# A change to a kernel

A Trainium2 kernel in Tile. Each change is traced through the code before it is run; then its result is given, and at the end why.

## The inputs

From the reference program:

~~~python
D_MODEL = 1024
BATCH = 1
SEQ = 512
DEPTH = 2
N_MIXERS = 2
HEAD_SIZE = 64
N_HEADS = D_MODEL // HEAD_SIZE
DECAY_LORA = max(32, int(round(D_MODEL ** 0.5 * 1.8 / 32)) * 32)
AAA_LORA = max(32, int(round(D_MODEL ** 0.5 * 1.8 / 32)) * 32)
GATE_LORA = max(32, int(round(D_MODEL ** 0.8 * 0.6 / 32)) * 32)
D_FF = int(round(8 * D_MODEL / 3 / 256)) * 256
CONV_WIDTH = 31
N_RWKV = (DEPTH + 1) // 2
N_CONV = DEPTH // 2
RMS_EPS = 1e-6
LN_EPS = 1e-5
GN_EPS = 64e-5
L2_EPS = 1e-12
kernel_name = 'hybrid_rwkv7_conformer_macaron'
_first_inputs = setup_inputs
_narrow_inputs = setup_inputs
~~~

The reference program's inputs, by name, type and shape:

~~~text
x: float32 [1, 512, 1024]
norm_gains: float32 [2, 3, 1024]
ffn_w_gate: float32 [2, 2, 1024, 2816]
ffn_w_up: float32 [2, 2, 1024, 2816]
ffn_w_down: float32 [2, 2, 2816, 1024]
rwkv_mu: float32 [1, 6, 1024]
rwkv_w_rkv: float32 [1, 3, 1024, 1024]
rwkv_w0: float32 [1, 1024]
rwkv_w1: float32 [1, 1024, 64]
rwkv_w2: float32 [1, 64, 1024]
rwkv_a0: float32 [1, 1024]
rwkv_a1: float32 [1, 1024, 64]
rwkv_a2: float32 [1, 64, 1024]
rwkv_g1: float32 [1, 1024, 160]
rwkv_g2: float32 [1, 160, 1024]
rwkv_k_k: float32 [1, 1024]
rwkv_k_a: float32 [1, 1024]
rwkv_r_k: float32 [1, 16, 64]
rwkv_ln_gain: float32 [1, 1024]
rwkv_ln_bias: float32 [1, 1024]
rwkv_w_out: float32 [1, 1024, 1024]
conv_w_in: float32 [1, 1024, 2048]
conv_b_in: float32 [1, 2048]
conv_dw: float32 [1, 31, 1024]
conv_dw_b: float32 [1, 1024]
conv_ln_gain: float32 [1, 1024]
conv_ln_bias: float32 [1, 1024]
conv_w_out: float32 [1, 1024, 1024]
conv_b_out: float32 [1, 1024]
final_norm: float32 [1024]
~~~

## The kernel

This version passes the check below. Parts that the changes do not touch are left out, as marked.

~~~python
import heapq
import math
from contextlib import ExitStack
import numpy as np
import concourse.bass as bass
import concourse.bacc as bacc
import concourse.tile as tile
from concourse import mybir
from concourse.bass_utils import run_bass_kernel_spmd
F32 = mybir.dt.float32
F32R = mybir.dt.float32r
I32 = mybir.dt.int32
AF = mybir.ActivationFunctionType
ALU = mybir.AluOpType
P = 128
T = 512
D = 1024
NB = D // P
F = 2816
FB = F // P
GRP = 11
WT = 8
CH = 64
NC = T // CH
TB = T // P
H = T // 2
HB = TB // 2
GL = 80
CW = 31
RMS_EPS = 1e-6
LN_EPS = 1e-5
GN_EPS = 64e-5
L2_EPS = 1e-12
DEC = math.exp(-0.5)
SLOT = 520
NSLOT = 76
WB = 2
YW = 6
LOOK = 60
AHEAD = 3
VECS = ["g0", "g1", "g2", "g3", "g4", "g5", "fin",
        "mu0", "mu1", "mu2", "mu3", "mu4", "mu5",
        "w0", "a0", "kk", "ka", "rk", "lng", "lnb",
        "cba", "cbg", "dwb", "clg", "clb", "cbo"]
VIX = {n: i for i, n in enumerate(VECS)}
LEVELS = [16, 32]
TAPS = [(22, 9)] * 4 + [(12, 7)] * 4
HJ = 11
DEFER = 600
DKIND = ("v", "w")
WG = [(0, 8)]
ORDER = """K(0,1,2,3)+X("lora")+X("mr")+W2(0,1)+R(0,1)+A(0)+W2(2,3)+R(2,3)+A(1)
+K(4,5)+W2(4,5)+R(4,5)+K(6,7)+W2(6,7)+R(6,7)+X("g1")+X("mv")+V(0,1)
+B(0)+V(2,3)+A(2)+B(1)+V(4,5)+A(3)+B(2)+V(6,7)+A(4)+B(3)+A(5)+W(0,(0,8))+X("prep",1,0)
+B(4)+F(2)+A(6)+B(5)+F(2)+A(7)+B(6)+F(2)+B(7)""".replace("\n", "")
def cols(h):
    return slice(0, T) if h == 2 else slice(h * H, h * H + H)
def program():
    def gu(f, js, h=2):
        return [("gu", f, j, h) for j in js]
    def dn(f, js, last, h=2):
        return [("dn", f, tuple(js), m, h, last) for m in range(NB)]
    def ffn(f, j0=0):
        g = GRP if j0 < GRP else FB
        out = gu(f, range(j0, g)) + dn(f, range(g), g == FB)
        if g < FB:
            out += gu(f, range(g, FB)) + dn(f, range(g, FB), True)
        return out
    fill = gu(1, range(HJ), 0)
    K = lambda *ps: [("k", p) for p in ps]
    R = lambda *ps: [("r", p) for p in ps]
    V = lambda *ps: [("v", p) for p in ps]
    W2 = lambda *ps: [("w2", p) for p in ps]
    A = lambda u: [("a", u)]
    B = lambda u: [("b", u)]
    W = lambda h, g: [("w", h, m, g) for m in range(NB)]
    F = lambda n: [fill.pop(0) for _ in range(min(n, len(fill)))]
    out = [("prep", 0, 2)] + ffn(0) + [("rwkv",)]
    out += eval(ORDER, {}, dict(K=K, R=R, V=V, W2=W2, A=A, B=B, W=W, F=F, X=lambda *s: [s]))
    out += fill
    out += [("w", 1, m, g) for g in WG for m in range(NB)] + [("prep", 1, 2)] + gu(1, range(HJ), 1) + ffn(1, HJ)
    out += [("prep", 2, 2)] + ffn(2)
    out += [("conv",), ("prep", 3, 2)] + ffn(3)
    return out
PROG = program()
def constants():
    i = np.arange(CH)
    s, t = i[:, None], i[None, :]
    two = lambda m: np.concatenate([m, m], 0).astype(np.float32)
    parts = {}
    parts["ones"] = np.ones((P, P), np.float32)
    parts["ident"] = np.eye(P, dtype=np.float32)
    parts["bones"] = np.kron(np.eye(2), np.ones((CH, CH))).astype(np.float32)
    for h in range(2):
        e = np.zeros((2, 1))
        e[h] = 1
        parts[f"id{h}"] = np.kron(e, np.eye(CH))
        parts[f"cen{h}"] = np.kron(e, np.eye(CH) - 1.0 / CH)
    strict, incl = (t > s), (t >= s)
    parts["gm"] = two(np.concatenate([strict, incl], 1))
    parts["id16"] = np.broadcast_to(np.eye(16).reshape(1, 256), (P, 256)).astype(np.float32)
    for b in LEVELS:
        parts[f"m{b}"] = two((s // (2 * b) == t // (2 * b)) & (s // b > t // b))
    parts["reset"] = np.broadcast_to((np.arange(T) % CH != 0), (P, T)).astype(np.float32)
    parts["sel"] = np.kron(np.eye(2), np.ones((CH, 1))).astype(np.float32)
    offs, o = {}, 0
    for k, v in parts.items():
        offs[k] = (o, o + v.shape[1])
        o += v.shape[1]
    return offs, np.concatenate(list(parts.values()), 1).astype(np.float32)
COFF, CARR = constants()
class Op:
    __slots__ = ("i", "engs", "meth", "args", "kw", "touch", "cost", "need", "succ", "ready",
                 "end", "eng", "aset", "rows", "bulk", "key")
SIGSET = {"Sigmoid": 1, "Tanh": 2, "Exp": 3, "Silu": 4}
class Sched:
    LAT = 0.2
    WINDOW = 1500
    TICK = 10.24 / 3
    WARM = 3072
    SMALL = 350
    MARG = 1.25
    def __init__(self, tc):
        self.tc = tc
        self.nc = tc.nc
        self.ops = []
        self.extra = []
        self.defer = 0
        self.hist = {}
        self.cap = {}
        self.tiles = {}
        self.vector = _Rec(self, "vector")
        self.scalar = _Rec(self, "scalar")
        self.gpsimd = _Rec(self, "gpsimd")
        self.tensor = _Rec(self, "tensor")
        self.sync = _Rec(self, "sync")
        self.both = _Rec(self, "vector", "gpsimd")
        self.copier = _Rec(self, "scalar", "vector")
    def tile(self, pool, shape, dtype, name, tag, bufs):
        t = pool.tile(shape, dtype, name=name, tag=tag, bufs=bufs)
        self.cap[tag] = bufs
        self.tiles[t.tensor.name] = tag
        return t
    @staticmethod
    def box(ap):
        dims = [tuple(d) for d in ap.ap]
        off = ap.offset
        name = ap.tensor.name
        if ap.space == bass.MemoryType.DRAM:
            return name, 0, 1, off, off + sum((n - 1) * s for s, n in dims) + 1
        ps, pn = dims[0]
        p0 = off // ps if ps else 0
        f0 = off - p0 * ps
        if ap.space == bass.MemoryType.PSUM:
            return name, p0, p0 + pn, 0, T
        return name, p0, p0 + pn, f0, f0 + sum((n - 1) * s for s, n in dims[1:]) + 1
    def after(self, eng, ap, n=1):
        self.extra.append([eng, ap, n])
    def add(self, engs, meth, args, kw):
        op = Op()
        op.i = len(self.ops)
        op.engs, op.meth, op.args, op.kw = engs, meth, args, kw
        op.need, op.succ, op.ready, op.end, op.eng = 0, [], 0.0, None, None
        op.aset, op.rows, op.bulk = None, 0.0, False
        op.key = (op.i + (self.defer if engs[0] == "tensor" else 0), op.i)
        aps = [a for a in args if isinstance(a, bass.AP)]
        aps += [a for a in kw.values() if isinstance(a, bass.AP)]
        n = 1
        for s, c in tuple(aps[0].ap)[1:]:
            n *= c
        if engs[0] == "tensor":
            op.bulk = args[1].dtype == F32R
            op.rows = n * (1 if op.bulk or meth == "transpose" else 2) * args[1].ap[0][1] / P
        op.cost = {e: self.price(e, meth, args, kw, aps, n) for e in engs}
        if meth == "activation":
# ... lines 176 to 178 left out
        for k, ap in enumerate(aps):
# ... lines 180 to 185 left out
            for e in h:
                o, w, a0, a1, b0, b1 = e
                if a0 < p1 and p0 < a1 and b0 < f1 and f0 < b1:
                    if (w or wr) and o is not op:
                        deps.add(o.i)
                    if wr and p0 <= a0 and a1 <= p1 and f0 <= b0 and b1 <= f1:
                        continue
                keep.append(e)
            keep.append((op, wr, p0, p1, f0, f1))
            self.hist[name] = keep
        for x in self.extra:
            if x[0] != engs[0]:
                continue
            x[2] -= 1
            name, p0, p1, f0, f1 = self.box(x[1])
            for o, w, a0, a1, b0, b1 in self.hist[name]:
                if w and a0 < p1 and p0 < a1 and b0 < f1 and f0 < b1 and o is not op:
                    deps.add(o.i)
        self.extra = [x for x in self.extra if x[2]]
        for d in deps:
            self.ops[d].succ.append(op)
        op.need = len(deps)
        self.ops.append(op)
    @staticmethod
    def lag(a, b):
        if b == "tensor":
            return 0.0 if a == "tensor" else 0.26
        if a == "tensor":
            return 0.2
        return 0.1 if a == b == "gpsimd" else 0.14
    def price(self, e, meth, args, kw, aps, n):
        if meth == "dma_start":
            op_n = n * aps[0].ap[0][1] * 4
            return op_n / 320e3 if e == "sync" else (4.4 if aps[0].space == bass.MemoryType.DRAM else 2.9 if op_n < 1e5 else 4.2)
        if e == "tensor":
            lhs = args[1]
            k, m = lhs.ap[0][1], lhs.ap[1][1]
            if lhs.dtype == F32R:
                return max(0.107, n * 0.4219e-3)
            if meth == "transpose":
                return 0.109
            full = max(0.2, n * 1.676e-3)
            return full if m > 64 else max(0.08, n * 0.95e-3)
        psum = any(a.space == bass.MemoryType.PSUM for a in aps)
        if e == "vector":
            if meth == "tensor_scalar" and not psum:
                return 0.115 + n * 0.9e-3 if n >= CH else 0.08
            fast = meth == "tensor_copy" and not psum
            ptr = sum(1 for a in aps[1:] if a.ap[0][1] >= CH and a.ap[1][1] == 1 and len(a.ap) == 2)
            return (66 + n * (0.5 if fast else 1.0)) / 960 + (0.06 if ptr and n >= CH else 0)
        if e == "scalar":
            ptr = sum(1 for a in aps[2:])
# ... lines 238 to 242 left out
        if meth == "tensor_scalar":
            return 0.14 + n * 5.2e-3
        return 0.11 + n * (2.23e-3 if len([a for a in aps if a.ap[1:]]) > 2 else 1.1e-3)
    def order(self):
        ops = self.ops
        users = {}
        for op in ops:
            for t in op.touch:
                users.setdefault(t, []).append(op.i)
        left = {t: len(u) for t, u in users.items()}
        ev = {}
        for t, u in users.items():
            ev.setdefault(self.tiles[t], []).append((u[0], 1, t))
            ev[self.tiles[t]].append((u[-1], -1, t))
        for l in ev.values():
            l.sort(key=lambda v: (v[0], -v[1]))
        evpos = {g: 0 for g in ev}
        live, free_at = {g: 0 for g in ev}, {g: [0.0] * self.cap[g] for g in ev}
        state = {t: 0 for t in users}
        win, act, warm = 0, 0.0, False
        clock = {"vector": 0.0, "scalar": 0.0, "gpsimd": 0.0, "tensor": 0.0, "sync": 0.0}
        dma = [0.0]
        aset = [None]
        ready = {e: [] for e in clock}
        ready["bulk"] = []
        done = [False] * len(ops)
        front = 0
        for op in ops:
            if op.need == 0:
                for e in op.engs:
                    heapq.heappush(ready[e], op.key)
        out = []
        def fits(op):
            new = {}
            for t in op.touch:
                if state[t] == 0:
                    new.setdefault(self.tiles[t], []).append(t)
            when = 0.0
            for g, ts in new.items():
                k = live[g] + len(ts)
                if k > self.cap[g]:
                    return None
                when = max(when, sorted(free_at[g])[len(ts) - 1])
                if op.i == front:
                    continue
                cnt = k
                l = ev[g]
                j = evpos[g]
                while j < len(l) and (l[j][0] < front and state[l[j][2]] == 2):
                    j += 1
                evpos[g] = j
                skip = set(ts)
                while j < len(l) and l[j][0] < op.i:
                    i, d, t = l[j]
                    j += 1
                    if t in skip:
                        continue
                    if d > 0:
                        if state[t] == 0:
                            cnt += 1
                            if cnt > self.cap[g]:
                                return None
                    elif state[t] != 2:
                        cnt -= 1
            return when
        total = len(ops)
        while len(out) < total:
            best = None
            for e, h in ready.items():
                if e == "bulk":
                    continue
                tmp, cand, n = [], None, 0
                while h and n < LOOK:
                    k = heapq.heappop(h)
                    i = k[1]
                    if done[i]:
                        continue
                    tmp.append(k)
                    n += 1
                    op = ops[i]
                    if i > front + self.WINDOW:
                        continue
                    if len(op.engs) > 1:
                        o = [x for x in op.engs if x != e][0]
                        if max(clock[o], op.ready) + op.cost[o] < max(clock[e], op.ready) + op.cost[e]:
                            continue
                    w = fits(op)
                    if w is None:
                        continue
                    st = max(clock[e], op.ready, w)
                    if cand is None or st < cand[0] - 1e-9:
                        cand = (st, i)
                    if st <= clock[e] + 1e-9:
                        break
                for k in tmp:
                    heapq.heappush(h, k)
                if cand and (best is None or cand < best[:2]):
                    best = (cand[0], cand[1], e)
            if best is None:
                f = ops[front]
                raise RuntimeError(f"cannot place {f.meth} {f.touch} {live} {f.need} {[t for t in state if state[t] == 1]}")
            st, i, e = best
            op = ops[i]
            if e == "tensor" and not op.bulk and st <= clock[e] + 0.3:
                rest = (win + 1) * self.TICK - st
                low = 0 < rest and act + self.SMALL * rest < self.WARM * self.MARG
                h = ready["bulk"]
                while low and h:
                    kj = heapq.heappop(h)
                    j = kj[1]
                    if done[j]:
                        continue
                    o = ops[j]
                    w = fits(o)
                    if w is not None and max(o.ready, w) <= st + 0.05:
                        st = max(clock[e], o.ready, w)
                        i, op = j, o
                    else:
                        heapq.heappush(h, kj)
                    break
            c = op.cost[e]
            if e == "tensor":
                while st >= (win + 1) * self.TICK:
                    warm, act, win = act >= self.WARM, 0.0, win + 1
                c *= 1 if warm else 2
                rest = (win + 1) * self.TICK - st
                f = min(1.0, rest / c)
                act += f * op.rows
                if f < 1:
                    warm, act, win = act >= self.WARM, (1 - f) * op.rows, win + 1
            if op.meth == "dma_start":
                clock[e] = st + (0.06 if e == "sync" else 0.09)
                if e == "sync":
                    dma[0] = max(dma[0], st) + c
                    op.end = dma[0] + 2.3
                else:
                    op.end = st + c
            else:
                if op.aset and op.aset != aset[0]:
                    if not (op.aset == 2 and aset[0]):
                        c += 1.3
                        aset[0] = op.aset
                op.end = st + c
                clock[e] = op.end
            op.eng = e
            done[i] = True
            out.append(op)
            while front < total and done[front]:
                front += 1
            for t in op.touch:
                g = self.tiles[t]
                if state[t] == 0:
                    state[t] = 1
                    live[g] += 1
                    free_at[g].remove(min(free_at[g]))
                left[t] -= 1
                if left[t] == 0:
                    state[t] = 2
                    live[g] -= 1
                    free_at[g].append(op.end + self.LAT)
            for s in op.succ:
                s.need -= 1
                s.ready = max(s.ready, op.end + self.lag(e, s.engs[0]))
                if s.need == 0:
                    for x in s.engs:
                        heapq.heappush(ready[x], s.key)
                    if s.bulk:
                        heapq.heappush(ready["bulk"], s.key)
        self.span = max(clock.values())
        return out
    def emit(self):
        for op in self.order():
            m = op.meth
            eng = getattr(self.nc, op.eng)
            if m == "copy":
                m = "copy" if op.eng == "scalar" else "tensor_copy"
            self.tc.keep_in_program_order(getattr(eng, m)(*op.args, **op.kw))
class _Rec:
    def __init__(self, s, *engs):
        self.s, self.engs = s, engs
    def __getattr__(self, meth):
        return lambda *a, **k: self.s.add(self.engs, meth, a, k)
class Net:
    def __init__(self, ctx, tc, xT, wst, cvec, cst, dwv, outT):
        self.tc = tc
        self.s = Sched(tc)
        self.nc = nc = self.s
        self.wst = wst
        self.outT = outT
        self.dwv = dwv
        ep = ctx.enter_context
        self.cp = ep(tc.tile_pool(name="cp", bufs=1))
        self.wp = ep(tc.tile_pool(name="wp", bufs=WB))
        self.sp = ep(tc.tile_pool(name="sp", bufs=NSLOT))
        self.ms = ep(tc.tile_pool(name="ms", bufs=2))
        self.ps = ep(tc.tile_pool(name="ps", bufs=6, space=bass.MemoryType.PSUM))
        self.dp = ep(tc.tile_pool(name="dp", bufs=1, space=bass.MemoryType.DRAM))
        self.vec = self.cp.tile([P, len(VECS), NB], F32, name="vec")
        nc.sync.dma_start(self.vec, cvec)
        self.x = []
        for b in range(NB):
            t = self.slot(f"x{b}")
            nc.sync.dma_start(t, xT[:, b])
            self.x.append(t)
        self.cst = self.cp.tile([P, cst.shape[1]], F32, name="cst")
        nc.sync.dma_start(self.cst, cst)
        self.wtiles = {}
        self.wnext = 0
        self.wpos = 0
        self.leng = nc.vector
        self.cnt = 0
        self.sq, self.rs, self.fs = {}, {}, {}
    def c(self, name):
        a, b = COFF[name]
        return self.cst[:, a:b]
    def slot(self, name, dt=F32, n=T):
        t = self.s.tile(self.sp, [P, SLOT], dt, name, "s", NSLOT)
        return t[:, :n]
    def v(self, name, b):
        return self.vec[:, VIX[name], b:b + 1]
    def psum(self, name):
        return self.s.tile(self.ps, [P, T], F32, name, "b", 6)
    def wfetch(self):
        i = self.wnext
        nc = self.nc
        self.wnext += 1
        raw = self.s.tile(self.wp, [P, WT, P], F32, f"wr{i}", "wr", 3)
        nc.sync.dma_start(raw, self.wst[i])
        h = self.s.tile(self.wp, [P, WT, P], F32R, f"wh{i}", "wh", WB)
        l = self.s.tile(self.wp, [P, WT, P], F32R, f"wl{i}", "wl", WB)
        nc.scalar.copy(h, raw)
        self.leng.tensor_tensor(l, raw, h.bitcast(F32), ALU.subtract)
        self.wtiles[i] = (h, l)
    def wblk(self):
        i, j = divmod(self.wpos, WT)
        self.wpos += 1
        while self.wnext <= i + 1 and self.wnext < self.wst.shape[0]:
            self.wfetch()
        h, l = self.wtiles[i]
        return h[:, j, :], l[:, j, :]
    def mmw(self, ps, wh, wl, xh, xl, start, stop):
        mm = self.nc.tensor.matmul
        mm(ps, wh, xh, start=start, stop=False)
        mm(ps, wh, xl, start=False, stop=False)
        mm(ps, wl, xh, start=False, stop=stop)
    def mm3(self, ps, xh, xl, start, stop):
        wh, wl = self.wblk()
        self.mmw(ps, wh, wl, xh, xl, start, stop)
    def proj(self, ps, acts):
        n = len(acts)
        for kb in range(n):
            self.mm3(ps, *acts[kb], kb == 0, kb == n - 1)
    def split(self, src, name, eng=None, out=None):
        nc = self.nc
        h, l = out or (self.slot(name + "h", F32R), self.slot(name + "l", F32R))
        nc.scalar.copy(h, src)
        (eng or nc.vector).tensor_tensor(l, src, h.bitcast(F32), ALU.subtract)
        return h, l
    def pair(self, out, lhs, rhs, start, stop):
        for h in range(2):
            sl = slice(CH * h, CH * h + CH)
            self.nc.tensor.matmul(out[sl], lhs[sl], rhs[sl], start=start, stop=stop)
    def turn(self, out, src):
        for t in range(TB):
            sl = slice(t * P, t * P + P)
            self.nc.tensor.transpose(out[:, sl], src[:, sl], self.c("ident"))
    def scratch(self, name):
        t = self.dp.tile([P, 2400], F32, name=name)
        view = lambda off, ap: bass.AP(tensor=t.tensor, offset=off, ap=ap)
        cs = CH * T + CH
        whole = [view(i * 4 * cs, [[T, P], [cs, n], [1, CH]]) for i, n in ((0, NC), (0, 4), (1, 4))]
        return whole + [view(h * CH * T, [[16 * T + 16, 32], [T, 16], [1, 16]]) for h in range(2)]
    def rsqrt(self, y, v, n):
        nc = self.nc
        self.cnt += 1
        y0 = self.s.tile(self.ms, [P, 64], I32, f"rq{self.cnt}", "rq", 2)[:, :n]
        a = self.s.tile(self.ms, [P, 64], F32, f"ra{self.cnt}", "ra", 2)[:, :n]
        nc.vector.tensor_scalar(y0, v.bitcast(I32), -0.5, 1597463007.0, ALU.mult, ALU.add)
        src = y0.bitcast(F32)
        for _ in range(3):
            nc.vector.tensor_tensor(a, src, src, ALU.mult)
            nc.vector.scalar_tensor_tensor(a, a, -0.5, v, ALU.mult, ALU.mult)
            nc.vector.scalar_tensor_tensor(y, a, 1.5, src, ALU.add, ALU.mult)
            src = y
    def prep_block(self, b, gname, nm, h, l, cs):
        nc = self.nc
        nc.scalar.mul(h, self.x[b][:, cs], self.v(gname, b))
        nc.vector.scalar_tensor_tensor(l, self.x[b][:, cs], self.v(gname, b), h.bitcast(F32),
                                       ALU.mult, ALU.subtract)
        return h, l
    def prep_full(self, gname, nm):
        return [self.prep_block(b, gname, nm, self.slot(f"{nm}h{b}", F32R),
                                self.slot(f"{nm}l{b}", F32R), cols(2)) for b in range(NB)]
    def prep_half(self, gname, nm, h):
        out = []
        for b in range(NB):
            if b % 2 == 0:
                th, tl = (self.slot(f"{nm}{x}{h}_{b}", F32R) for x in "hl")
            c = cols(b % 2)
            out.append(self.prep_block(b, gname, nm, th[:, c], tl[:, c], cols(h)))
        return out
    def sq_block(self, b, nm, h=2):
        nc = self.nc
        c = cols(h)
        if b == 0:
            if nm not in self.sq:
                self.sq[nm] = self.slot(f"{nm}sq")
            nc.scalar.activation(self.sq[nm][:, c], self.x[b][:, c], AF.Square)
        else:
            s = self.slot(f"{nm}sq{b}_{h}")[:, c]
            nc.scalar.activation(s, self.x[b][:, c], AF.Square)
            nc.gpsimd.tensor_tensor(self.sq[nm][:, c], self.sq[nm][:, c], s, ALU.add)
    def rstd(self, nm, h=2):
        nc = self.nc
        ts = range(*cols(h).indices(T))[::P]
        n = len(ts)
        if nm not in self.rs:
            self.rs[nm] = self.slot(nm + "rs")
        ps = self.psum(f"{nm}st{h}")
        for i, t in enumerate(ts):
            nc.tensor.matmul(ps[:, i:i + 1], self.sq[nm][:, t:t + P],
                             self.c("ones")[:, 0:1], start=True, stop=True)
        m = self.s.tile(self.ms, [P, TB], F32, f"{nm}ms{h}", "rm", 2)[:, :n]
        y = self.s.tile(self.ms, [P, TB], F32, f"{nm}ry{h}", "ry", 2)[:, :n]
# ... lines 567 to 569 left out
    def bcast(self, m, y, nm, r):
        nc = self.nc
        n = m.shape[1]
        self.rsqrt(y, m, n)
        bc = self.psum(nm + "bc")
        for t in range(n):
            nc.tensor.matmul(bc[:, t * P:(t + 1) * P], y[:, t:t + 1].broadcast_to([P, P]),
                             self.c("ident"), start=True, stop=True)
        nc.scalar.copy(r, bc[:, :n * P])
    def state(self, f):
        return self.fs.setdefault(f, {"acts": {}, "rs": set(), "hid": {}})
    def step_prep(self, f, h):
        g, nm = f"g{(0, 2, 3, 5)[f]}", f"f{f}_{h}"
        self.state(f)["acts"][h] = self.prep_full(g, nm) if h == 2 else self.prep_half(g, nm, h)
    def step_gu(self, f, j, h):
        nc = self.nc
        st = self.state(f)
        cs = cols(h)
        n = cs.stop - cs.start
        acts = st["acts"][h] if h in st["acts"] else [(a[:, cs], b[:, cs]) for a, b in st["acts"][2]]
        pg = self.psum(f"f{f}g{j}_{h}")[:, :n]
        self.proj(pg, acts)
        for i in ({0, 1} if h == 2 else {h}) - st["rs"]:
            whole = h == 2 and not st["rs"]
            self.rstd(f"n{f}", 2 if whole else i)
            st["rs"] |= {0, 1} if whole else {i}
            if whole:
                break
        rs = self.rs[f"n{f}"][:, cs]
        pu = self.psum(f"f{f}u{j}_{h}")[:, :n]
# ... lines 600 to 605 left out
        nc.vector.tensor_tensor(g, pu, s, ALU.mult)
        if j not in st["hid"]:
            st["hid"][j] = [self.slot(f"f{f}h{j}{x}", F32R) for x in "hl"]
        self.split(g, None, out=[t[:, cs] for t in st["hid"][j]])
    def step_dn(self, f, js, m, h, last):
        nc = self.nc
        cs = cols(h)
        hid = self.state(f)["hid"]
        pd = self.psum(f"f{f}d{m}_{js[0]}_{h}")[:, :cs.stop - cs.start]
        self.proj(pd, [[t[:, cs] for t in hid[j]] for j in js])
        x = self.x[m][:, cs]
        nc.vector.scalar_tensor_tensor(x, pd, 0.5, x, ALU.mult, ALU.add)
        if last:
            self.sq_block(m, ("nr", "n2", "nc", "nf")[f], h)
    def step_rwkv(self):
        nc = self.nc
        vec, gp, act = nc.vector, nc.gpsimd, nc.scalar
        rs = self.rstd("nr")
        self.xspill = xspill = self.dp.tile([P, NB, T], F32, name="xspill")
        xn = []
        for b in range(NB):
# ... lines 627 to 629 left out
            nc.sync.dma_start(xspill[:, b], self.x[b])
            xn.append(t)
        self.xn = xn
        self.om = om = self.cp.tile([P, 6, NB], F32, name="om")
        i0 = VIX["mu0"]
        gp.tensor_scalar(om, self.vec[:, i0:i0 + 6, :], -1.0, 1.0, ALU.mult, ALU.add)
        self.hv = hv = self.cp.tile([P, 3, NB], F32, name="hv")
        gp.tensor_scalar(hv[:, 0], self.vec[:, VIX["a0"]], 0.5, None, ALU.mult)
        gp.tensor_scalar(hv[:, 1], self.vec[:, VIX["ka"]], 0.5, None, ALU.mult)
        gp.tensor_scalar(hv[:, 2], self.vec[:, VIX["ka"]], -0.5, 1.0, ALU.mult, ALU.add)
        self.dl = [self.scratch(f"dl{i}") for i in range(2)]
# ... lines 641 to 645 left out
        self.ku, self.ru, self.vu, self.su = {}, {}, {}, {}
        self.yo, self.gate, self.back = {}, {}, False
        self.carry = self.slot("carry")
        self.units = {u: self.unit(u) for u in range(NB)}
        self.mk = self.mix(2)
        self.rn = {}
    def mix(self, i):
        nc = self.nc
        out = []
        for b in range(NB):
            t = self.slot(f"mt{i}_{b}")
            nc.scalar.mul(t, self.xn[b][:, 1:], self.om[:, i, b:b + 1])
            nc.vector.scalar_tensor_tensor(t, self.xn[b][:, :T], self.v(f"mu{i}", b), t,
                                           ALU.mult, ALU.add)
            out.append(self.split(t, f"mx{i}_{b}", nc.gpsimd if b % 2 else nc.vector))
        return out
    def unpack(self, d, nm, p, ps, op):
        for h in range(2):
            u = NB // 2 * h + p // 2
            if u not in d:
                d[u] = self.slot(f"{nm}{u}")
            op(d[u][:, cols(p % 2)], ps[:, cols(h)])
    def step_k(self, p):
# ... lines 669 to 671 left out
        ps = self.psum(f"k{p}")
        self.proj(ps, self.mk)
        self.unpack(self.ku, "ku", p, ps, nc.scalar.copy)
        sq = self.slot(f"ksq{p}")
        nc.scalar.activation(sq, ps, AF.Square, scale=self.v("kk", p))
        for t in range(TB):
            o = p % 2 * 2 * TB + t * 2
            nc.tensor.matmul(self.kps[:, o:o + 2], sq[:, t * P:(t + 1) * P],
                             self.c("sel"), start=True, stop=True)
        if p % 2:
            kn = self.s.tile(self.ms, [P, 4 * TB], F32, f"kn{p}", "kn", 2)
            self.rn[p // 2] = self.s.tile(self.ms, [P, 4 * TB], F32, f"rn{p}", "rn", NB // 2)
            nc.vector.tensor_scalar(kn, self.kps[:, :4 * TB], L2_EPS * L2_EPS, None, ALU.max)
            self.rsqrt(self.rn[p // 2], kn, 4 * TB)
    def step_lora(self):
        act = self.nc.scalar
        mw = self.mix(1)
        ma = self.mix(4)
# ... lines 690 to 694 left out
        lt = self.slot("lt")
        act.activation(lt[:CH], pw[:CH], AF.Tanh)
        act.copy(lt[CH:], pa[CH:])
        self.lth, self.ltl = self.split(lt, "lt")
    def step_w2(self, p):
        ps = self.psum(f"w2_{p}")
        wh, wl = self.wblk()
        self.mmw(ps, wh[:CH], wl[:CH], self.lth[:CH], self.ltl[:CH], True, True)
        self.unpack(self.su, "su", p, ps, lambda o, i: self.nc.scalar.activation(
            o, i, AF.Sigmoid, bias=self.v("w0", p)))
    def step_g1(self):
        nc = self.nc
        mg = self.mix(5)
        self.gh = []
        for i in range(2):
            ps = self.psum(f"g1_{i}")
            self.proj(ps, mg)
            t = self.slot(f"gl{i}")
            nc.scalar.activation(t, ps, AF.Sigmoid)
            self.gh.append(self.split(t, f"gl{i}", nc.gpsimd))
    def step_mr(self):
        self.mr = self.mix(0)
    def step_mv(self):
        self.mv = self.mix(3)
    def step_r(self, p):
        ps = self.psum(f"r{p}")
        self.proj(ps, self.mr)
        self.unpack(self.ru, "ru", p, ps, self.nc.scalar.copy)
    def step_v(self, p):
        ps = self.psum(f"v{p}")
        self.proj(ps, self.mv)
        self.unpack(self.vu, "vu", p, ps, self.nc.scalar.copy)
    def step_a(self, u):
        next(self.units[u])
    def step_b(self, u):
        next(self.units[u])
    def step_w(self, h, m, g):
        nc = self.nc
        u0 = NB // 2 * h
        if not self.back:
            self.back = True
            for b in range(NB):
                self.x[b] = self.slot(f"xr{b}")
                self.s.after("sync", self.yo[max(0, g[1] // 2 - 2)][1])
                nc.sync.dma_start(self.x[b], self.xspill[:, b])
        ps = self.psum(f"wo{h}_{m}_{g[0]}")[:, :H]
        self.s.after("tensor", self.yo[u0 + max(0, g[1] // 2 - 2)][1])
        self.proj(ps, [[t[:, cols(p % 2)] for t in self.yo[u0 + p // 2]] for p in range(*g)])
        x = self.x[m][:, cols(h)]
# ... lines 744 to 746 left out
    def unit(self, p):
# ... lines 748 to 752 left out
        nc = self.nc
        vec, gp, act = nc.vector, nc.gpsimd, nc.scalar
        S = lambda n: self.slot(f"{n}_{p}")
        c3 = lambda t: t.rearrange("p (c t) -> p c t", c=NC)
        bc = lambda m, n=NC: m.unsqueeze(1).broadcast_to([P, n, m.shape[1]])
        pa = self.psum(f"a2_{p}")
        if p >= AHEAD:
            self.s.after("tensor", self.gate[p - AHEAD])
        th = S("th")
        for i, pr in enumerate(prs):
            wh, wl = self.wblk()
            self.mmw(pa[:, cols(i)], wh[CH:], wl[CH:], lth[CH:, hc], ltl[CH:, hc], True, True)
        for i, pr in enumerate(prs):
            act.activation(th[:, cols(i)], pa[:, cols(i)], AF.Tanh, bias=hv[:, 0, pr:pr + 1], scale=0.5)
        cs = S("cs")
        self.s.after("vector", th)
# ... lines 769 to 771 left out
        gp.memset(pt[:, :, 0:1], 1.0)
        act.activation(pt[:, :, 1:], c3(cs), AF.Exp, scale=-DEC)
        ni = S("ni")
        act.activation(ni, cs, AF.Exp, scale=DEC)
        pn = self.psum(f"kn{p}")
        rb = S("rb")
        act.copy(rb.rearrange("p (i x t) -> p i x t", i=2, t=CH),
                 rn.rearrange("p (i x) -> p i x", i=2)[:, :, 2 * HB * hf:2 * HB * hf + 2 * HB]
                 .unsqueeze(3).broadcast_to([P, 2, 2 * HB, CH]))
        self.turn(pn, rb)
        kk = S("kk")
# ... lines 783 to 795 left out
        KA = lambda h, c: ka[h][c // 4][:, c % 4].rearrange("p a t -> p (a t)")
        pc = self.s.tile(self.ms, [P, NC], F32, f"pc{p}", "pc", 3)
# ... lines 798 to 824 left out
        for i in range(2):
            gp.tensor_tensor(bkh[i].rearrange("p (c x) -> p c x", x=P), bkc[i],
                             pc[:, 4 * i:4 * i + 4].unsqueeze(2).broadcast_to([P, NC // 2, P]), ALU.mult)
        gb = []
        mm = nc.tensor.matmul
        for lhs, tag, rows in ((ob, "b", own), (ok, "k", oth)):
            for i in range(2):
                ps = self.psum(f"G{tag}{p}_{i}")
                for ci in range(NC // 2):
                    c = i * (NC // 2) + ci
                    for h in range(2):
                        mm(ps[rows[h], ci * P:ci * P + P], bkc[i][own[h], ci, lhs[h]],
                           KA(h, c)[own[h]], start=True, stop=True)
                x3 = lambda t: t.rearrange("p (c x) -> p c x", x=P)
                if tag == "b":
                    g = S(f"Gb{i}")
                    vec.tensor_tensor(x3(g), x3(ps), bc(self.c("gm"), NC // 2), ALU.mult)
                    gb.append(g.rearrange("p (c k t) -> p c k t", k=2, t=CH))
                else:
                    for h in range(2):
# ... lines 845 to 847 left out
        G = lambda l, c, kind: l[c // 4][:, c % 4, kind, :]
# ... lines 849 to 853 left out
        for i in range(2):
            act.dma_start(dl[1 + i], gb[i][:, :, 0, :])
        for h in range(2):
            act.dma_start(lb[32 * h:32 * h + 32], dl[3 + h])
        self.s.after("gpsimd", gb[1])
        gp.tensor_copy(tb.rearrange("p a b -> p (a b)"), self.c("id16")[:P // 2])
        for i in range(15):
            n, m = 15 - i, i + 1
            o = tm[:, :n * m].rearrange("p (t c) -> p t c", c=m)
            vec.tensor_tensor(o, lb[:, i, i + 1:].unsqueeze(2).broadcast_to([P // 2, n, m]),
                              tb[:, i, :m].unsqueeze(1).broadcast_to([P // 2, n, m]), ALU.mult)
            vec.tensor_tensor(tb[:, i + 1:, :m], tb[:, i + 1:, :m], o, ALU.add)
        for h in range(2):
            act.dma_start(dt_[3 + h], tb[32 * h:32 * h + 32])
        t16 = S("t16")
        act.dma_start(c3(t16), dt_[0])
        tt, ti, xs = S("tt"), S("ti"), S("xs")
        vec.transpose(tt, t16)
        src = t16
        for b in LEVELS:
            ps = self.psum(f"X{p}_{b}")
            for c in range(NC):
                sl = slice(c * CH, c * CH + CH)
                self.pair(ps[:, sl], G(gb, c, 0), src[:, sl], True, True)
            vec.tensor_tensor(c3(xs), c3(ps), bc(self.c(f"m{b}")), ALU.mult)
            ps = self.psum(f"D{p}_{b}")
            for c in range(NC):
                sl = slice(c * CH, c * CH + CH)
                if b < 32:
                    self.pair(ps[:, sl], tt[:, sl], xs[:, sl], True, True)
                else:
                    self.pair(ps[:, sl], xs[:, sl], tt[:, sl], True, True)
            if b < 32:
                vec.tensor_tensor(ti, ps, src, ALU.add)
# ... lines 888 to 894 left out
        for i in range(2):
            ps = self.psum(f"tk{i}{p}")
            self.turn(ps, bkh[i])
            d = S(f"bk{i}")
            act.copy(d, ps)
            bk.append(d.rearrange("p (c h j) -> p c h j", h=2, j=CH))
        ps = self.psum(f"tv{p}")
        for c in range(NC):
            sl = slice(c * CH, c * CH + CH)
            for h in range(2):
                mm(ps[oth[h], sl], v[:, sl], self.c(f"cen{h}"), start=True, stop=True)
        MV, UV = [S(f"mv{h}") for h in range(2)], [S(f"uv{h}") for h in range(2)]
        for h in range(2):
            act.copy(UV[h][oth[h]], ps[oth[h]])
            act.copy(MV[h][oth[h]], ps[oth[h]])
            for i, pr in enumerate(prs):
                o = MV[h][own[h], i * H:i * H + CH]
# ... lines 912 to 916 left out
        ps = self.psum(f"bo{p}")
        nc.tensor.matmul(ps, self.c("bones"), k2, start=True, stop=True)
        vec.tensor_tensor(v, ps, v, ALU.mult)
        self.gate[p] = d
        for ci in range(NC):
# ... lines 922 to 926 left out
            pz = self.s.tile(self.ps, [P, T], F32, f"z{p}_{c}", "z", 2)
            z = self.s.tile(self.ms, [P, CH], F32, f"z{p}_{c}", "zs", 4)
            for h in range(2):
                mm(pz[own[h], 0:CH], KA(h, c)[:, :CH], MV[h][:, sl], start=True, stop=True)
            vec.tensor_copy(z, pz[:, 0:CH])
            self.pair(pz[:, CH:2 * CH], tt[:, sl], z, True, True)
            for h, e in ((0, nc.vector), (1, nc.scalar)):
                o = own[h]
                (e.tensor_copy if h == 0 else e.copy)(UV[h][o, sl], pz[o, CH:2 * CH])
            if last and hf:
                continue
            for h in range(2):
                mm(pz[own[h], 2 * CH:3 * CH], bk[c // 4][:, c % 4, h], UV[h][:, sl], start=True, stop=True)
            for h in range(2):
                o = own[h]
# ... lines 942 to 944 left out
        py = self.psum(f"y{p}")
        self.s.after("tensor", UV[1][own[1], YW * CH:YW * CH + CH], 2)
        for c in range(NC):
            sl = slice(c * CH, c * CH + CH)
            for h in range(2):
                mm(py[own[h], sl], MV[h][:, sl], KA(h, c)[:, CH:], start=True, stop=False)
            for h in range(2):
                o = own[h]
                mm(py[o, sl], UV[h][o, sl], G(gb, c, 1)[o], start=False, stop=True)
        y, sq = S("y"), S("ysq")
        act.copy(y, py)
        act.activation(sq, y, AF.Square)
        ps = self.psum(f"gs{p}")
        for t in range(TB):
            nc.tensor.matmul(ps[:, 2 * t:2 * t + 2], sq[:, t * P:(t + 1) * P], self.c("sel"),
                             start=True, stop=True)
        m = self.s.tile(self.ms, [P, 8], F32, f"gm{p}", "gm", 2)
        ry = self.s.tile(self.ms, [P, 8], F32, f"gr{p}", "gr", 2)
        vec.tensor_scalar(m, ps[:, :8], 1.0 / CH, GN_EPS, ALU.mult, ALU.add)
        self.rsqrt(ry, m, 8)
        ps = self.psum(f"gb{p}")
        rb = S("gr")
        act.copy(rb.rearrange("p (x t) -> p x t", t=CH), ry.unsqueeze(2).broadcast_to([P, 2 * TB, CH]))
        self.turn(ps, rb)
        vec.tensor_tensor(y, ps, y, ALU.mult)
# ... lines 970 to 972 left out
        pg = self.psum(f"g2_{p}")
        self.s.after("tensor", m)
        for j, pr in enumerate(prs):
            c = cols(j)
# ... lines 977 to 985 left out
    def step_conv(self):
        nc = self.nc
        vec, gp, act = nc.vector, nc.gpsimd, nc.scalar
        dw = self.cp.tile([P, NB, CW], F32, name="dw")
        nc.sync.dma_start(dw, self.dwv)
        acts = self.prep_full("g4", "cv")
        rs = None
        hp = []
        ident = self.c("ident")
        accs = []
        for b in range(NB):
            pa = self.psum(f"ca{b}")
            self.proj(pa, acts)
            if rs is None:
                rs = self.rstd("nc")
            pg = self.psum(f"cg{b}")
# ... lines 1002 to 1004 left out
            vec.tensor_tensor(tg, pg, rs, ALU.mult)
            act.activation(tg, tg, AF.Sigmoid, bias=self.v("cbg", b))
            h = self.slot(f"ch{b}")
            vec.scalar_tensor_tensor(h, ta, self.v("cba", b), tg, ALU.add, ALU.mult)
            accs.append(self.taps(b, h, dw, *TAPS[b]))
        pm = self.psum("lnm")
        for b in range(NB):
            nc.tensor.matmul(pm, self.c("ones"), accs[b], start=b == 0, stop=b == NB - 1)
        mean = self.slot("mean")
        act.mul(mean, pm, 1.0 / D)
# ... lines 1015 to 1022 left out
        m = self.s.tile(self.ms, [P, TB], F32, "lm", "rm", 2)
        y = self.s.tile(self.ms, [P, TB], F32, "ly", "ry", 2)
# ... lines 1025 to 1070 left out
    def step_final(self):
        nc = self.nc
        rs = self.rstd("nf")
        for b in range(NB):
            o = self.slot(f"o{b}")
            nc.vector.scalar_tensor_tensor(o, self.x[b], self.v("fin", b), rs, ALU.mult, ALU.mult)
            nc.sync.dma_start(self.outT[:, b], o)
def blocks(w):
    k, n = w.shape
    return w.reshape(k // P, P, n // P, P).transpose(2, 0, 1, 3)
class Weights:
    def __init__(self, i):
        ix = [(l, j) for l in range(2) for j in range(2)]
        self.gate = [blocks(i["ffn_w_gate"][a]) for a in ix]
        self.up = [blocks(i["ffn_w_up"][a]) for a in ix]
        self.down = [blocks(i["ffn_w_down"][a]) for a in ix]
        self.r, self.k, self.v = (blocks(i["rwkv_w_rkv"][0, j]) for j in range(3))
        self.w1a1 = blocks(np.concatenate([i["rwkv_w1"][0], i["rwkv_a1"][0]], 1))
        g1, g2 = i["rwkv_g1"][0], i["rwkv_g2"][0]
        z = np.zeros((D, P - GL), np.float32)
        self.g1 = blocks(np.concatenate([g1[:, :GL], z, g1[:, GL:], z], 1))
        self.g2 = blocks(np.concatenate([g2[:GL], z.T, g2[GL:], z.T], 0))
        self.w2 = blocks(np.concatenate([i["rwkv_w2"][0], i["rwkv_a2"][0]], 0))
        self.wo = blocks(i["rwkv_w_out"][0])
        self.ci, self.co = blocks(i["conv_w_in"][0]), blocks(i["conv_w_out"][0])
# ... lines 1096 to 1132 left out
def stream(parts):
    s = np.concatenate(parts)
    pad = -s.shape[0] % WT
    if pad:
        s = np.concatenate([s, np.zeros((pad, P, P), np.float32)])
    return np.ascontiguousarray(s.reshape(-1, WT, P, P).transpose(0, 2, 1, 3))
def xlay(x):
    return np.ascontiguousarray(x[0].T.reshape(NB, P, T).transpose(1, 0, 2))
_INS = ["xT", "wst", "cvec", "cst", "dwv"]
def layout(i):
    w = Weights(i)
    dw = i["conv_dw"][0].T.reshape(NB, P, CW).transpose(1, 0, 2)
    return {"xT": xlay(i["x"]), "wst": stream([b for s in PROG for b in w.of(*s)]),
            "cvec": vectors(i), "cst": CARR, "dwv": np.ascontiguousarray(dw)}
def trunk(tc, xT, wst, cvec, cst, dwv, outT):
    with ExitStack() as ctx:
        n = Net(ctx, tc, xT, wst, cvec, cst, dwv, outT)
        for b in range(NB):
            n.sq_block(b, "n0")
        for kind, *a in PROG + [("final",)]:
            n.s.defer = DEFER if (kind in DKIND or kind == "gu" and a[2] < 2) else 0
            getattr(n, "step_" + kind)(*a)
        n.s.emit()
def kernel(**inputs):
    arrays = layout({k: np.asarray(v) for k, v in inputs.items()})
    nc = bacc.Bacc("TRN2", target_bir_lowering=False, num_devices=1)
    args = [nc.dram_tensor(n, arrays[n].shape, F32, kind="ExternalInput").ap() for n in _INS]
    out = nc.dram_tensor("outT", (P, NB, T), F32, kind="ExternalOutput").ap()
    with tile.TileContext(nc) as tc:
        trunk(tc, *args, out)
    r = run_bass_kernel_spmd(nc, [arrays], core_ids=[0])
    o = np.asarray(r.results[0]["outT"])
    return np.ascontiguousarray(o.transpose(1, 0, 2).reshape(D, T).T)[None]
~~~

## The check

Each version is built for the chip and then run in the instruction-level simulator with its race detector on. The run must end, and the outputs must be finite and agree with the reference within bounds. A version can fail by a data race, a semaphore race, a deadlock, NaN or inf, wrong values, a read of memory that it has not written, or a refusal by the build. The simulator fills memory that was never written with NaN and refuses most reads of bytes that still belong to an earlier tile. Tile gives a tile its slot at its first write; tiles of one tag take their slots in the order in which the code first writes them, while other ready work may be reordered; a deadlock over slots is found when the kernel is built. The race detector takes semaphore waits and drains, with what follows from them, as order. Queue order serves between TensorE's matmuls and transposes, except in the row-tile case below; on another engine it does not order a compute instruction's write after an earlier compute instruction's read, whatever the distance. It also counts as data races, when nothing orders them, two engines on one PSUM bank and 32-partition quadrant, reads included; two matmuls from different row tiles of one tiling mode into one bank and quadrant; and two Pool instructions in which different Q7 cores both read or both write the same 16 partitions, the cores being counted from each operand's start partition. A wait on an engine's compute instruction covers its earlier compute instructions. Most reads of SBUF or PSUM bytes last written under another tensor's name are refused, padding included.

## Change 1, to the kernel above

~~~diff
--- before.py
+++ after.py
@@ -120,12 +120,14 @@
     WARM = 3072
     SMALL = 350
     MARG = 1.25
+    WMARG = 1.0
     def __init__(self, tc):
         self.tc = tc
         self.nc = tc.nc
         self.ops = []
         self.extra = []
         self.defer = 0
+        self.warmer, self.warm0 = None, 0
         self.hist = {}
         self.cap = {}
         self.tiles = {}
@@ -343,6 +345,7 @@
                 raise RuntimeError(f"cannot place {f.meth} {f.touch} {live} {f.need} {[t for t in state if state[t] == 1]}")
             st, i, e = best
             op = ops[i]
+            low = False
             if e == "tensor" and not op.bulk and st <= clock[e] + 0.3:
                 rest = (win + 1) * self.TICK - st
                 low = 0 < rest and act + self.SMALL * rest < self.WARM * self.MARG
@@ -360,6 +363,26 @@
                     else:
                         heapq.heappush(h, kj)
                     break
+            if e == "tensor" and self.warmer and ops[self.warm0].end is not None:
+                n = 0
+                while live["b"] < self.cap["b"] and n < 8:
+                    t = clock[e]
+                    while t >= (win + 1) * self.TICK:
+                        warm, act, win = act >= self.WARM, 0.0, win + 1
+                    rest = (win + 1) * self.TICK - t
+                    wc = 0.216 if warm else 0.432
+                    f = sorted(free_at["b"])[0]
+                    gap = st - t > wc and max(t, f) + wc < st + 0.05
+                    need = act + self.SMALL * max(0.0, (win + 1) * self.TICK - st) < self.WARM * self.WMARG
+                    if not need or f > t or not (gap or (low and not op.bulk)):
+                        break
+                    act += 512
+                    clock[e] = t + wc
+                    free_at["b"].remove(f)
+                    free_at["b"].append(clock[e] + self.LAT)
+                    st = max(st, clock[e])
+                    out.append(None)
+                    n += 1
             c = op.cost[e]
             if e == "tensor":
                 while st >= (win + 1) * self.TICK:
@@ -412,6 +435,9 @@
         return out
     def emit(self):
         for op in self.order():
+            if op is None:
+                self.tc.keep_in_program_order(self.warmer())
+                continue
             m = op.meth
             eng = getattr(self.nc, op.eng)
             if m == "copy":
@@ -451,6 +477,9 @@
         self.wpos = 0
         self.leng = nc.vector
         self.cnt = 0
+        self.idr = self.cp.tile([P, P], F32R, name="idr")
+        nc.scalar.copy(self.idr, self.c("ident"))
+        self.s.warmer, self.s.warm0 = self.warm, len(self.s.ops) - 1
         self.sq, self.rs, self.fs = {}, {}, {}
     def c(self, name):
         a, b = COFF[name]
@@ -462,6 +491,12 @@
         return self.vec[:, VIX[name], b:b + 1]
     def psum(self, name):
         return self.s.tile(self.ps, [P, T], F32, name, "b", 6)
+    def warm(self):
+        self.cnt += 1
+        t = self.ps.tile([P, T], F32, name=f"warm{self.cnt}", tag="b", bufs=6)
+        rhs = self.idr.unsqueeze(1).broadcast_to([P, T // P, P])
+        return self.tc.nc.tensor.matmul(t.rearrange("p (a b) -> p a b", b=P), self.idr, rhs,
+                                        start=True, stop=True)
     def wfetch(self):
         i = self.wnext
         nc = self.nc
~~~

### Trace

1. The hunks, in order.
- `WMARG = 1.0`: a constant of the scheduling model.
- `self.warmer, self.warm0 = None, 0`: two fields of `Sched`.
- `low = False`: a default before the bulk-swap branch.
- New block in `order`: appends up to 8 `None` entries to `out` before a tensor op. It alters `clock["tensor"]`, `act`, `win`, `warm`, `st` and `free_at["b"]`.
- `emit`: a `None` calls `self.warmer()`.
- `Net.__init__`: new tile `idr`, [128,128] F32R in pool `cp`, written by ScalarE from `cst`. `warm0` is the index of that copy.
- `warm`: a PSUM tile [128,512] F32, tag "b", bufs 6, written by one matmul with `idr` as both operands and never read.

2. The loop bound of `order`. The printed lines are `total = len(ops)` and `while len(out) < total:`, and the diff leaves both as they are. In the passing version every trip ends in one `out.append(op)`, so `len(out)` counts placed ops. The new block adds `out.append(None)` to the same list. Does `len(out)` still count placed ops? With k entries of `None` and r real ops, `len(out) = r + k`.
- Trip with no warmer: r grows by 1.
- Trip with n warmers: r grows by 1, `len(out)` by n + 1.
- Last trip: the loop ends once r + k >= total, so r is about total − k.

`return out` follows, and `emit` issues only what is in `out`. The last k or so ops in the model's placement order are never emitted. Nothing after the loop checks `front == total`. The effect depends on whether k > 0 and on which ops come last.

3. Is k > 0? The gate is `e == "tensor" and self.warmer and ops[self.warm0].end is not None`. `self.warmer` is a bound method, so it is true.

The ops before `warm0` are the `vec` DMA (0), eight `x` DMAs (1 to 8), the `cst` DMA (9) and the `idr` copy (10), so `warm0` = 10. The `cst` width is 128·3 + 4·64 + 128 + 256 + 2·64 + 512 + 2 = 1666 columns, 852,992 bytes, priced 2.67. The `x` loads are 262,144 bytes each, 0.82 each, 6.55 together, and `vec` costs 0.33. The modelled `cst` end is about 9.55 + 2.3 = 11.9, and the copy is placed near 12.0.

The first weight load `wr0` is 524,288 bytes, 1.64, behind `cst` in `dma[0]`, and ends near 13.5. The `h` copy follows it, so the first `mmw` matmul is ready after 14. Ops are picked by smallest start, so the `idr` copy is placed before it. The first tensor op could instead be an `rstd` matmul, but it opens a "b" tile after `pg` in index order and needs `cst` too, so it starts at 12 or later.

First trip with the gate open, tensor idle so far:
- `t = clock[e]` = 0, `act` = 0, `win` = 0, `live["b"]` = 0 < 6, f = 0.0.
- `wc` = 0.432, and `gap` is true since st > 12.
- `need`: 0 + 350·max(0, 3.41 − st) = 0 < 3072, true.
- Entries 1 to 6 raise `act` to 3072 and `clock` to 2.59.
- At the seventh test `3072 < 3072` is false and the loop breaks.

That gives k = 6 from this one trip. If an earlier tensor op slips in before the copy is placed, the same test applies at each later gap. The RWKV units have many low-activity stretches where `low and not op.bulk` holds, so k grows further. k > 0 follows from the printed lines.

4. Which ops come last? `PROG + [("final",)]` ends in `step_final`: `rstd("nf")`, then per b a `scalar_tensor_tensor` into `o{b}` and `nc.sync.dma_start(self.outT[:, b], o)`.

All eight vector ops read `rs`, which depends on `sq["nf"]`. That tile is built from `sq_block` of all eight blocks after the last `dn` steps, so almost every other op in the program precedes these 16. Their placement runs o0, then the store of block 0 interleaved with o1, and so on, and the store of block 7 is placed last.
- With k = 6, the dropped tail holds the stores of about blocks 5 to 7 and their vector ops.
- With k of 16 or more, all stores are dropped, then the ops of `rstd` and `bcast`, then the last `dn` matmuls.

For every k >= 1 at least `outT[:, 7]` is never written. The simulator fills unwritten memory with NaN, and `kernel` returns `outT` whole, so the output holds NaN.

5. Does the truncation cause an earlier fault? `out` is a prefix of a dependency-respecting order: an op enters `ready` only at `s.need == 0`. Every emitted reader therefore has its recorded writers emitted before it, and no read of unwritten bytes arises from the cut. An accumulation group may be left without `stop`. The Trainium skill, PSUM — Partial Sum Buffer, states that the last-matmul flag has no observable effect on the hardware. Tiles created through `slot` or `psum` whose users were all dropped get no first write and so take no slot. What the builder does with such a tile is not printed, and a refusal there is a lesser possibility.

6. The writer of `idr`. `nc.scalar.copy(self.idr, ...)` goes through `Sched.add` and writes all 128×128 elements under the name `idr`. A `None` is appended only after `ops[self.warm0].end` is set, which happens in the trip that appends the copy. The copy is thus emitted before any warm matmul, and Tile orders the ScalarE write before the TensorE read. ScalarE writing F32R from F32 is a compute copy, not a casting DMA. The size is 512 bytes per partition; the space total cannot be formed from the printed lines.

7. Legality of the warm matmul. `lhsT` is [128,128] F32R. `rhs` is [128,4,128] with step 0 on the middle dim, 512 columns. The output is [128,4,128] F32, 2 KiB, one bank, with `start=True`. Partitions come from dim 0 in all three operands. The Trainium skill does not say whether a zero step in the moving operand is accepted, so a build refusal remains a small open risk.

8. PSUM slots. Tag "b" has 6 banks and tag "z" has 2, 8 in all, and `warm` reuses "b" with the same bufs. A warm tile is written only when `live["b"] < 6` in emission order. With 5 live it takes the sixth slot, its only accessor is the matmul itself, and it is released on completion. If the free slot's previous tile still has a reader running, that reader was emitted earlier and depends only on earlier ops, so the slot wait has no cycle. The new tile owns its bank, and the release of the old tile orders its readers ahead of the warm write. Its `start=True` clears bits only in that bank, which holds no open group.

9. Model edits. `st = max(st, clock[e])` and the `free_at["b"]` swap keep the list length and change only times. `fits(op)` rests on `live` and `state`, which the block leaves untouched. The names `warm{cnt}` carry a unique counter. Lines of `add`, `price` and `rstd` are partly left out, and the finding does not rest on them.

10. Weighing. The warm matmul's operands, slots and ordering close in steps 6 to 8, with small open risks at the build (zero-step operand, unused tiles). The loop bound does not close: `len(out) < total` counts `None` entries, k is at least 6, and the dropped tail includes output stores. This happens at trace time on every schedule. The forecast is a run that builds and ends without a race, leaving part or all of `outT` unwritten and read back as NaN.

Verdict before the run: it produces NaN or inf (chance of passing: 3 in 100).

### Result

The version produced NaN or inf.

~~~text
output 0 (1, 512, 1024): relative error nan (under 2e-2 is asked for); farthest at (0, 0, 0): nan for 1.0680879354476929; 524288 of 524288 elements are not finite
~~~

## Trying a fix

Steps 2 to 4 found this: each `out.append(None)` spends one trip of `while len(out) < total`, so the last stores vanish. All 524288 elements being non-finite fits at least 16 warmers, enough to drop all eight stores. The bound must rest on placed ops alone, which `front` does.

~~~diff
--- before.py
+++ after.py
@@ -309,5 +309,5 @@
             return when
         total = len(ops)
-        while len(out) < total:
+        while front < total:
             best = None
             for e, h in ready.items():
~~~

`front` reaches `total` only when every op is done, so all stores are emitted and warmers stay in place. The previous run already built with the zero-step operand. The newly emitted tail brings no new kind of instruction. The remaining risk is a race where a row-tiled matmul reuses a warm bank with no reader between; the `py` group already mixes full-height and 64-row matmuls in one bank, which makes that unlikely. Chance of passing: 89 in 100.

The patched version passed the check.

The run confirms that bounding the loop by `front` cures the fault with the warmers kept; no part of the change is given up, and the race the forecast weighed did not show. It was not run on a chip. "At least 16 warmers" is a looser bound than needed: by the model's order about 14 entries likely drop all eight stores already. How many warmers were placed was not counted.

## Why change 1 failed

The rule comes from the code: a loop that ends on the length of a list is complete only while each entry is one placed op. In the original kernel `out.append(op)` was the only append, which protected the bound. `front` advances only over `done` ops, so every real op is placed however many warmers are added. A chip would be harmed too: the program lacks the stores, so `outT` never receives the result.

The trace in hindsight. Step 2 found the cause; step 4 tied it to the stores.

Step 4 is false in "the stores of about blocks 5 to 7 and their vector ops". In the model a store is ready 0.14 after its vector op ends, while the next vector op starts at once. The last six ops are then likely stores 4 to 7 with o6 and o7. From store 0 on there are 8 stores and 6 vector ops, so about 14 entries already drop every store.

Step 3's sizes and its first-trip count of 6 recompute. Its "k grows further" was a guess, which the wholly non-finite output supports. Its timing of the `idr` copy rests on left-out `price` lines.

Step 9 is false in saying that `fits(op)` rests only on `live` and `state`: `fits` also reads `free_at`, which the block changes. That moves only the start time that `fits` returns, not whether it returns `None`.

The build accepted the zero-step operand (step 7) and, in the failing run, any unused tiles (step 5). The patched version's pass bears out the ordering of the `idr` write (step 6) and the PSUM slots (step 8) in the simulator.

To carry over. When a change appends filler entries to a scheduler's output list, check every loop bound that uses that list's length as the count of placed work, and find which ops are placed last.
